# Rescheduling of the conv-channel projections out of the last prompt head into the paged sample attention, with matching PSUM rings, weight loads, page-turn placement and an mLSTM wait

A Trainium2 kernel in raw Bass, reviewed for correctness before it was run.

## The reference

~~~python
import math
import jax
import jax.numpy as jnp
from jax import lax
import numpy as np
D_MODEL = 1024
BATCH = 1
SEQ = 1024
DEPTH = 2
DEC_BATCH = 8
DEC_SEQ = 4
PAST_LEN = 2048
PAGE_SIZE = 128
N_EVEN = (DEPTH + 1) // 2
N_ODD = DEPTH // 2
CONV_CH = D_MODEL // 2
CONV_W = 3
DA_HEADS = 4
DA_DIM = D_MODEL // (4 * DA_HEADS)
DA_WIDTH = 2 * DA_HEADS * DA_DIM
IN0 = 3 * CONV_CH + 3 * DA_WIDTH
ML_HEADS = 4
ML_DIM = D_MODEL // ML_HEADS
ML_CHUNK = 64
IN1 = 4 * D_MODEL + 2 * ML_HEADS
D_FF = -(-8 * D_MODEL // (3 * 256)) * 256
Q_BLOCK = 128
EPS = 1e-6
kernel_name = "hybrid_conv_diffattn_mlstm_decode_step"
def rmsnorm(x, g):
    xf = x.astype(jnp.float32)
    y = xf * lax.rsqrt(jnp.mean(xf * xf, axis=-1, keepdims=True) + EPS)
    return (y * g.astype(jnp.float32)).astype(x.dtype)
def swiglu(x, w_gu, w_down):
    gate, up = jnp.split(x @ w_gu, 2, axis=-1)
    return (jax.nn.silu(gate) * up) @ w_down
def lambda_init(layer):
    return 0.8 - 0.6 * math.exp(-0.3 * layer)
def short_conv(u, conv_w, buf):
    s = u.shape[1]
    ext = jnp.concatenate([buf.astype(u.dtype), u], axis=1)
    y = ext[:, 0:s] * conv_w[0]
    for j in range(1, CONV_W):
        y = y + ext[:, j:j + s] * conv_w[j]
    return y, ext[:, s:]
def diff_attend(q, k, v, mask, lam):
    s = jnp.einsum('bqhcd,bkhcd->bhcqk', q, k).astype(jnp.float32) * (DA_DIM ** -0.5)
    s = jnp.where(mask, s, -jnp.inf)
    p = jax.nn.softmax(s, axis=-1)
    w = p[:, :, 0] - lam * p[:, :, 1]
    return jnp.einsum('bhqk,bkhe->bqhe', w.astype(v.dtype), v)
def mixer_conv_diffattn(u, conv_buf, past_k, past_v, w_in, conv_w, lam_vec, subln_g, w_out, lam_init):
    b, s, _ = u.shape
    proj = u @ w_in
    gate_b, gate_c, xin, q, k, v = jnp.split(
        proj, [CONV_CH, 2 * CONV_CH, 3 * CONV_CH, 3 * CONV_CH + DA_WIDTH, 3 * CONV_CH + 2 * DA_WIDTH], axis=-1)
    conv_y, conv_new = short_conv(gate_c * xin, conv_w, conv_buf)
    y_conv = gate_b * conv_y
    lf = lam_vec.astype(jnp.float32)
    lam = jnp.exp(jnp.sum(lf[0] * lf[1])) - jnp.exp(jnp.sum(lf[2] * lf[3])) + lam_init
    q = q.reshape(b, s, DA_HEADS, 2, DA_DIM)
    k_rows = k.reshape(b, s, DA_HEADS, 2 * DA_DIM)
    v_rows = v.reshape(b, s, DA_HEADS, 2 * DA_DIM)
    if past_k is None:
        keys = k_rows.reshape(b, s, DA_HEADS, 2, DA_DIM)
        n_blk = s // Q_BLOCK
        q_blocks = jnp.moveaxis(q.reshape(b, n_blk, Q_BLOCK, DA_HEADS, 2, DA_DIM), 1, 0)
        k_pos = jnp.arange(s)
        def one_block(args):
            q_blk, i = args
            q_pos = i * Q_BLOCK + jnp.arange(Q_BLOCK)
            return diff_attend(q_blk, keys, v_rows, k_pos[None, :] <= q_pos[:, None], lam)
        attn = lax.map(one_block, (q_blocks, jnp.arange(n_blk)))
        attn = jnp.moveaxis(attn, 0, 1).reshape(b, s, DA_HEADS, 2 * DA_DIM)
    else:
        p = past_k.shape[1]
        keys = jnp.concatenate([past_k.astype(k_rows.dtype), k_rows], axis=1).reshape(b, p + s, DA_HEADS, 2, DA_DIM)
        vals = jnp.concatenate([past_v.astype(v_rows.dtype), v_rows], axis=1)
        mask = jnp.arange(p + s)[None, :] <= (p + jnp.arange(s))[:, None]
        attn = diff_attend(q, keys, vals, mask, lam)
    attn = rmsnorm(attn, subln_g) * (1.0 - lam_init)
    mixed = jnp.concatenate([y_conv, attn.reshape(b, s, DA_WIDTH)], axis=-1) @ w_out
    return mixed, k_rows, v_rows, conv_new
def mlstm_chunkwise(q, k, v, log_i, log_f, c0, n0, m0):
    b, s, h, dh = q.shape
    L = ML_CHUNK if s % ML_CHUNK == 0 else s
    nc = s // L
    def chunks(a):
        a = a.reshape((b, nc, L, h) + a.shape[3:])
        return jnp.moveaxis(jnp.moveaxis(a, 1, 0), 3, 2)
    tri = jnp.tril(jnp.ones((L, L), dtype=bool))
    def step(carry, xs):
        c, n, m = carry
        qi, ki, vi, li, lf = xs
        bc = jnp.cumsum(lf, axis=-1)
        mt = bc + jnp.maximum(m[..., None], lax.cummax(li - bc, axis=2))
        log_d = bc[..., :, None] - bc[..., None, :] + li[..., None, :] - mt[..., :, None]
        dmat = jnp.exp(jnp.where(tri, log_d, -jnp.inf))
        inter = jnp.exp(bc + m[..., None] - mt)
        sqk = jnp.einsum('bhtd,bhsd->bhts', qi, ki) * dmat
        num = inter[..., None] * jnp.einsum('bhtd,bhde->bhte', qi, c) + jnp.einsum('bhts,bhse->bhte', sqk, vi)
        den = inter * jnp.einsum('bhtd,bhd->bht', qi, n) + jnp.sum(sqk, axis=-1)
        h_til = num / jnp.maximum(jnp.abs(den), jnp.exp(-mt))[..., None]
        m_end = mt[..., -1]
        w_end = jnp.exp(bc[..., -1:] - bc + li - m_end[..., None])
        decay = jnp.exp(bc[..., -1] + m - m_end)
        wk = w_end[..., None] * ki
        c_new = decay[..., None, None] * c + jnp.einsum('bhsd,bhse->bhde', wk, vi)
        n_new = decay[..., None] * n + jnp.sum(wk, axis=2)
        return (c_new, n_new, m_end), h_til
    (c, n, m), hs = lax.scan(step, (c0, n0, m0), (chunks(q), chunks(k), chunks(v), chunks(log_i), chunks(log_f)))
    hs = jnp.transpose(hs, (1, 0, 3, 2, 4)).reshape(b, s, h, dh)
    return hs, c, n, m
def mixer_mlstm(u, c0, n0, m0, w_in, b_if, mh_g, w_out):
    b, s, _ = u.shape
    proj = u @ w_in
    q, k, v, o, gates = jnp.split(proj, [D_MODEL, 2 * D_MODEL, 3 * D_MODEL, 4 * D_MODEL], axis=-1)
    gates = gates.astype(jnp.float32) + b_if.astype(jnp.float32)
    log_i = gates[..., :ML_HEADS]
    log_f = jax.nn.log_sigmoid(gates[..., ML_HEADS:])
    def heads(a):
        return a.astype(jnp.float32).reshape(b, s, ML_HEADS, ML_DIM)
    h_til, c, n, m = mlstm_chunkwise(heads(q), heads(k) * (ML_DIM ** -0.5), heads(v), log_i, log_f,
                                     c0.astype(jnp.float32), n0.astype(jnp.float32), m0.astype(jnp.float32))
    hcell = jax.nn.sigmoid(heads(o)) * h_til
    hc = hcell - jnp.mean(hcell, axis=-1, keepdims=True)
    hn = hc * lax.rsqrt(jnp.mean(hc * hc, axis=-1, keepdims=True) + EPS)
    hn = hn.reshape(b, s, D_MODEL) * mh_g.astype(jnp.float32)
    return hn.astype(u.dtype) @ w_out, c, n, m
def trunk(x, state_conv, cache_k, cache_v, page_table, state_C, state_n, state_m, norms,
          w_in0, conv_w0, lam0, subln_g0, w_out0, w_in1, b_if1, mh_g1, w_out1, w_gu, w_down):
    h = x
    ks, vs, convs, cs, ns, ms = [], [], [], [], [], []
    for layer in range(DEPTH):
        j = layer // 2
        g = norms[layer]
        u = rmsnorm(h, g[0])
        if layer % 2 == 0:
            if cache_k is None:
                past_k = None
                past_v = None
            else:
                nb = page_table.shape[0]
                past_k = cache_k[j, page_table].reshape(nb, -1, DA_HEADS, 2 * DA_DIM)
                past_v = cache_v[j, page_table].reshape(nb, -1, DA_HEADS, 2 * DA_DIM)
            mix, k_rows, v_rows, conv_new = mixer_conv_diffattn(
                u, state_conv[j], past_k, past_v, w_in0[j], conv_w0[j], lam0[j], subln_g0[j], w_out0[j],
                lambda_init(layer))
            ks.append(k_rows)
            vs.append(v_rows)
            convs.append(conv_new)
        else:
            mix, c, n, m = mixer_mlstm(u, state_C[j], state_n[j], state_m[j], w_in1[j], b_if1[j], mh_g1[j], w_out1[j])
            cs.append(c)
            ns.append(n)
            ms.append(m)
        h = h + rmsnorm(mix, g[1])
        h = h + rmsnorm(swiglu(rmsnorm(h, g[2]), w_gu[layer], w_down[layer]), g[3])
    return h, jnp.stack(ks), jnp.stack(vs), jnp.stack(convs), jnp.stack(cs), jnp.stack(ns), jnp.stack(ms)
def setup_inputs(seed: int = 0) -> dict:
    key = jax.random.key(seed)
    ks = jax.random.split(key, 24)
    n_pages = PAST_LEN // PAGE_SIZE
    n_used = DEC_BATCH * n_pages
    n_phys = n_used + n_used // 4
    def nrm(k, shape, scale):
        return jax.random.normal(k, shape, jnp.float32) * scale
    return {
        'x_prompt': nrm(ks[0], (BATCH, SEQ, D_MODEL), 1.0),
        'x_sample': nrm(ks[1], (DEC_BATCH, DEC_SEQ, D_MODEL), 1.0),
        'cache_k': nrm(ks[2], (N_EVEN, n_phys, PAGE_SIZE, DA_HEADS, 2 * DA_DIM), 1.0),
        'cache_v': nrm(ks[3], (N_EVEN, n_phys, PAGE_SIZE, DA_HEADS, 2 * DA_DIM), 1.0),
        'state_conv': nrm(ks[4], (N_EVEN, DEC_BATCH, CONV_W - 1, CONV_CH), 1.0),
        'state_C': nrm(ks[5], (N_ODD, DEC_BATCH, ML_HEADS, ML_DIM, ML_DIM), ML_DIM ** -0.5),
        'state_n': nrm(ks[6], (N_ODD, DEC_BATCH, ML_HEADS, ML_DIM), 1.0),
        'state_m': nrm(ks[7], (N_ODD, DEC_BATCH, ML_HEADS), 1.0),
        'page_table': jax.random.permutation(ks[8], n_phys)[:n_used].reshape(DEC_BATCH, n_pages).astype(jnp.int32),
        'norms': 1.0 + nrm(ks[9], (DEPTH, 4, D_MODEL), 0.05),
        'w_in0': nrm(ks[10], (N_EVEN, D_MODEL, IN0), D_MODEL ** -0.5),
        'conv_w0': nrm(ks[11], (N_EVEN, CONV_W, CONV_CH), CONV_W ** -0.5),
        'lam0': nrm(ks[12], (N_EVEN, 4, DA_DIM), 0.1),
        'subln_g0': 1.0 + nrm(ks[13], (N_EVEN, 2 * DA_DIM), 0.05),
        'w_out0': nrm(ks[14], (N_EVEN, D_MODEL, D_MODEL), D_MODEL ** -0.5),
        'w_in1': nrm(ks[15], (N_ODD, D_MODEL, IN1), D_MODEL ** -0.5),
        'b_if1': jnp.concatenate([nrm(ks[16], (N_ODD, ML_HEADS), 0.1),
                                  3.0 + nrm(ks[17], (N_ODD, ML_HEADS), 0.1)], axis=-1),
        'mh_g1': 1.0 + nrm(ks[18], (N_ODD, D_MODEL), 0.05),
        'w_out1': nrm(ks[19], (N_ODD, D_MODEL, D_MODEL), D_MODEL ** -0.5),
        'w_gu': nrm(ks[20], (DEPTH, D_MODEL, 2 * D_FF), D_MODEL ** -0.5),
        'w_down': nrm(ks[21], (DEPTH, D_FF, D_MODEL), D_FF ** -0.5),
    }
def reference(x_prompt, x_sample, cache_k, cache_v, state_conv, state_C, state_n, state_m, page_table,
              norms, w_in0, conv_w0, lam0, subln_g0, w_out0, w_in1, b_if1, mh_g1, w_out1, w_gu, w_down):
    bp = x_prompt.shape[0]
    conv0 = jnp.zeros((N_EVEN, bp, CONV_W - 1, CONV_CH), x_prompt.dtype)
    c0 = jnp.zeros((N_ODD, bp, ML_HEADS, ML_DIM, ML_DIM), jnp.float32)
    n0 = jnp.zeros((N_ODD, bp, ML_HEADS, ML_DIM), jnp.float32)
    m0 = jnp.zeros((N_ODD, bp, ML_HEADS), jnp.float32)
    y_prompt, k_p, v_p, conv_p, c_p, n_p, m_p = trunk(
        x_prompt, conv0, None, None, None, c0, n0, m0, norms,
        w_in0, conv_w0, lam0, subln_g0, w_out0, w_in1, b_if1, mh_g1, w_out1, w_gu, w_down)
    y_sample, k_s, v_s, conv_s, c_s, n_s, m_s = trunk(
        x_sample, state_conv, cache_k, cache_v, page_table, state_C, state_n, state_m, norms,
        w_in0, conv_w0, lam0, subln_g0, w_out0, w_in1, b_if1, mh_g1, w_out1, w_gu, w_down)
    return (y_prompt, y_sample, k_p, v_p, conv_p, c_p, n_p, m_p, k_s, v_s, conv_s, c_s, n_s, m_s)
_drawn_inputs = setup_inputs
def setup_inputs(seed=0):
    import zlib
    import numpy as np
    out = dict(_drawn_inputs(seed))
    spreads = {}
    factors = {}
    for name, (base, spread) in spreads.items():
        noise = np.random.default_rng([zlib.crc32(name.encode()), seed]).standard_normal(out[name].shape)
        drawn = base * np.exp(spread * noise) if base else spread * noise
        out[name] = jnp.asarray(drawn.astype(out[name].dtype))
    for name, factor in factors.items():
        out[name] = (out[name] * factor).astype(out[name].dtype)
    return out
~~~

## The kernel before

This version passed the check below.

Parts that the change does not touch are left out, as marked.

~~~python
import math
from collections import namedtuple
from contextlib import ExitStack
import concourse.bass as bass
from concourse import mybir
F32 = mybir.dt.float32
F16 = mybir.dt.float16
BF16 = mybir.dt.bfloat16
I32 = mybir.dt.int32
ALU = mybir.AluOpType
ACT = mybir.ActivationFunctionType
AX = mybir.AxisListType
ds = bass.ds
P = 128
D = 1024
KD = D // P
SEQ = 1024
NB, NS = 8, 4
TS = NB * NS
T = SEQ + TS
GW = T // 3
NTT = SEQ // P + 1
CH = D // 2
HEADS = 4
HC = CH // P
PAGE = 128
NPG = 16
DFF = 2816
KF = 11
WS = 64.0
EPS = 1e-6
LAM_INIT = 0.8 - 0.6 * math.exp(0.0)
BIG = 1e30
MLD = 256
SCALE_DA = 64 ** -0.5
RING = 16
SLOTS = 3
TG = 2 * TS
HW = T // 4
BLOCK = KD // 2 * P
GWD = 64
# ... lines 42 to 56 left out
def build(nc, x_p, x_s, cache_k, cache_v, state_conv, state_C, state_n, state_m, page_table, norms, w_in0,
# ... lines 58 to 60 left out
    with ctx:
        def sb(name, shape, dt=F32):
            return ctx.enter_context(nc.sbuf_tensor(name, shape, dt))
        def sem(name):
            return ctx.enter_context(nc.semaphore(name))
# ... lines 66 to 85 left out
        ps = ctx.enter_context(nc.psum_tensor("ps", [P, 8, 512], F32))
        GN = lambda layer, which: (layer * 4 + which) * KD
        GM, GS, GC = 64, 72, 73
# ... lines 89 to 111 left out
        BLOCK_AT = [BLOCK * 2 * i + (128 if i > 4 else 0) for i in range(8)]
# ... lines 113 to 158 left out
        GATE_ROWS = 32 + HEADS
# ... lines 160 to 162 left out
        SIX = (0, 1, 2, 3, 4, 5)
# ... lines 164 to 185 left out
        def add_visit(src, kt, role, n=P, k0=0, home=None):
# ... lines 187 to 200 left out
            return v
        def add_unit(v, by, g, col=0, ring=SIX):
            bank = ring[place["at"] % len(ring)]
            place["at"] += 1
# ... lines 205 to 210 left out
            return n
        def add_panel(v, by, ring=SIX):
            return [add_unit(v, by, g, ring=ring) for g in range(3)]
        def load_tile(sp, l):
# ... lines 215 to 242 left out
        def split_hi(act, v):
            kt, n = VISITS[v][1:3]
            act.wait_ge(w_loaded[LOADS[VISITS[v].load].sem], 16 * LOADS[VISITS[v].load].turn)
            if VISITS[v].prev:
                act.wait_ge(unit_done, max(last_unit(w) for w in VISITS[v].prev) + 1)
            if VISITS[v].role[0] == "block":
                if v in made_turn:
# ... lines 250 to 275 left out
        def splits_lo(dve, n):
            for v in split_at.get(n, ()):
                split_lo(dve, v)
        def drained(eng, n):
            eng.wait_ge(evac[UNITS[n].by], UNITS[n].turn)
        def unit_part(pe, n, x, ks):
            v, col, g, bank, prev = UNITS[n][0:5]
# ... lines 283 to 285 left out
            if ks[0] == 0:
                pe.wait_ge(w_ready, v + 1)
                if prev is not None:
                    drained(pe, prev)
            for k in ks:
                for q, (wp, xp) in enumerate(((0, 0), (0, 1), (1, 0))):
# ... lines 292 to 303 left out
        def cols(g):
            return slice(g * GW, (g + 1) * GW)
        def last_unit(v):
            return VISITS[v].units[-1]
        def w_cols(w, col):
            return w.rearrange("(k p) n -> p k n", p=P)[:, :, col]
        def p_cols(w, i):
            return w_cols(w, slice(i * P, i * P + P))
        PASS, WAVE, FFU, QV, WO1 = {}, {}, {}, [], []
        up_unit, gate_unit, before_up, last_up = {}, {}, {}, {}
        casts, cast_of, hid_made = {"n": 0}, {}, {}
# ... lines 315 to 317 left out
        RAW_AT = {"A11": (0, 0), "A12": (1, 0), "A22": (1, 1), "S1": (1, 1), "S3": (0, 1), "S2": (0, 0), "S4": (1, 0)}
# ... lines 319 to 326 left out
        def add_ffn_unit(v, g):
            kind, layer, half_, i = VISITS[v].role
            n = add_unit(v, "dve" if kind == "up" else "act", g)
            if kind == "up":
                before_up[n] = last_up.get(g)
# ... lines 332 to 347 left out
        USE = {"M1": "A11", "M2": "A12", "M3": "S4", "M4": "A22", "M5": "S1", "M6": "S2", "M7": "S3"}
        def add_products(layer, half_, firsts):
# ... lines 350 to 360 left out
            def add_block(p, name, when, load, places):
                use = at[p, [m for m in USE if USE[m] == name][0]]
                v = len(VISITS)
                def ready_at(i):
                    spans = [(BLOCK_AT[i], BLOCK_AT[i] + 2 * BLOCK)]
                    return max([ends[w] if w in ends else last_unit(w) for c, d, w in slot_tenants
                                if c < spans[0][1] and spans[0][0] < d] or [-1])
                fits = [i for i in places if ready_at(i) < when]
# ... lines 369 to 374 left out
            USE_OF = {USE[m]: m for m in USE}
# ... lines 376 to 397 left out
            for p, name in order:
# ... lines 399 to 402 left out
                bank = {"M2": 6, "M5": 4, "M3": 4}.get(name, 2 * (place["pair"] + p & 1))
                by = "act" if name in ("M1", "M6", "M7") or name == "M4" and kind == "gate" else "dve" if name != "M5" else None
                flush()
                turn = 0
                if by:
                    turns[by] += 1
                    turn = turns[by]
                if name in ("M1", "M2", "M5"):
                    events = sorted({holder[b] for b in (bank, bank + 1) if b in holder})
                else:
                    events = [at[p, {"M6": "M1", "M7": "M6", "M4": "M7", "M3": "M7"}[name]]]
                UNITS.append(Unit(visit_of[p, name], 0, None, bank, None, by, turn))
                VISITS[visit_of[p, name]].units.append(n)
                if name in ("M4", "M3", "M2"):
# ... lines 417 to 490 left out
        def add_last_down(layer, b, kept):
            PASS[b], stays = [], {}
            for g in range(3):
                PASS[b].append([])
                for i in range(KD):
                    if i not in stays:
                        v = add_visit(p_cols(w_down[layer, KF * P:2 * KF * P, :], i), KF, ("last", layer, g, i),
                                      home=kept.get(i))
                        if i in kept:
                            stays[i] = v
                    PASS[b][g].append(add_unit(stays.get(i, v), "dve", g))
        def in_col(h, m):
            c0 = (m // 2) * D + (m % 2) * P + h * MLD
            return w_cols(w_in1[0], slice(c0, c0 + P))
        for i in range(HEADS):
            for first, by in ((3 * CH, "act"), (4 * CH, "dve"), (5 * CH, "act")):
                add_panel(add_visit(w_cols(w_in0[0], slice(first + i * P, first + i * P + P)), KD, ("in0",)), by,
                          ring=(6, 7) if i or first == 5 * CH else SIX if first == 3 * CH else (3, 7, 1))
        KEY_UNITS = 9
        stage = 0
        for i in range(HC):
            for first, by in ((CH, "act"), (2 * CH, "dve"), (0, "dve")):
                v = add_visit(w_cols(w_in0[0], slice(first + i * P, first + i * P + P)), KD, ("in0",))
                for g in range(3):
                    add_unit(v, by, g, ring=(6, 7) if i == 0 else ((7, 6) if stage < KEY_UNITS else (2, 7))[stage % 2:stage % 2 + 1])
                    stage += i > 0
        place["at"] = 0
        for i in range(KD):
            add_visit(p_cols(w_out0[0], i), KD, ("out0", i), home=None if i < SLOTS else (10, 8, 9, 21, 22)[i - SLOTS])
        PASS[0] = [[add_unit(WO0 + i, "act", g) for i in range(KD)] for g in range(3)]
        for i in range(SLOTS, KD):
            late[WO0 + i] = PASS[0][0][i - 2]
        wave = [add_ffn_visit(0, 0, i // 2, ("gate", "up")[i % 2], home=(None, None, 26, 27)[i]) for i in range(4)]
        late[wave[2]], late[wave[3]] = PASS[0][2][3], PASS[0][2][6]
        FFU[0], FFU[1] = [], []
        early_q = []
        add_ffn(0, 0, wave, [lambda j=j: early_q.append(add_visit(in_col(0, j), KD, ("qkvo", 0, j), home=26 + j))
                             for j in range(2)])
        add_last_down(0, 1, {4: 21})
        GATES = add_visit(w_cols(w_in1[0], slice(4 * D, 4 * D + 2 * HEADS)), KD, ("gates",), n=2 * HEADS)
        QV.append(early_q + [add_visit(in_col(0, 2), KD, ("qkvo", 0, 2))])
        place["at"] = 0
        WAVE[1] = [add_unit(v, by, g) for g in range(3)
                   for v, by in ((GATES, "act"), (QV[0][0], "act"), (QV[0][1], "act"), (QV[0][2], "dve"))]
        for m in range(3, 8):
            QV[0].append(add_visit(in_col(0, m), KD, ("qkvo", 0, m)))
            add_panel(QV[0][m], "dve" if m == 3 else "act")
        late[QV[0][3]] = WAVE[1][8]
        holder_of_0 = holder[0]
        for h in range(1, HEADS):
            QV.append([])
            for m in range(8):
                QV[h].append(add_visit(in_col(h, m), KD, ("qkvo", h, m)))
                add_panel(QV[h][m], "dve" if m in (2, 3) else "act", ring=(6, 7))
        wave = {}
        for i in range(KD):
            WO1.append(add_visit(p_cols(w_out1[0, 0:6 * P, :], i), 6, ("out1", i)))
            add_panel(WO1[i], "act", ring=(6, 7))
            if i in (4, 5, 6):
                wave[i - 3] = add_ffn_visit(1, 0, (i - 3) // 2, ("gate", "up")[(i - 3) % 2], home=(8, 9, 27)[i - 4])
# ... lines 551 to 553 left out
        place["at"] = 0
        PASS[2] = [[add_unit(WO1B[i // 4], "act" if g else "dve", g, col=i % 4) for i in range(KD)] for g in range(3)]
        add_ffn(1, 2, [wave[i] for i in range(4)])
        late[wave[0]], late[wave[0] + 1] = PASS[2][2][0], WAVE[2][8]
        add_last_down(1, 3, {4: 21, 6: 26})
        END = len(VISITS)
        split_at, at = {}, 0
        for v in range(2, END):
            for w in VISITS[v].prev:
                at = max(at, last_unit(w) + 1)
            at = max(at, late.get(v, 0))
            assert at <= VISITS[v].units[0]
# ... lines 566 to 574 left out
        POOL_LO = (1, 3, 5)
# ... lines 576 to 584 left out
        AHEAD = 6
# ... lines 586 to 626 left out
        NORMS = (((0, 1), (0, 2)), ((0, 3), (1, 0)), ((1, 1), (1, 2)), ((1, 3),))
        PART_TURN = {(1, gg): gg for gg in range(6)}
# ... lines 629 to 761 left out
        PASS_ACT = ((2, 2, 1, 0, 1, 2, 2, 1), (2, 2, 1, 2, 1, 1, 1, 1))
        PASS_DVE = ((3, 2, 0, 0, 0, 2, 2, 1), (3, 2, 0, 0, 2, 1, 1, 1))
        SUM_AT, OUT_AT = (4, 3), 4
# ... lines 765 to 773 left out
        def act_last_units(act, b, g):
            for i, n in enumerate(PASS[b][g]):
                splits_hi(act, n)
                if UNITS[n].by == "act":
                    act.wait_ge(unit_done, n + 1)
                    act.activation(ybuf[:, i, cols(g)], ps[:, UNITS[n].bank, 0:GW], ACT.Copy, scale=1 / WS).then_inc(
# ... lines 780 to 782 left out
                if not (b < 2 and g and i in (SUM_AT[b] - 1, SUM_AT[b])):
                    splits_hi(act, n + 1)
                drained(act, n)
                act_square(act, 3 * b + g, i)
                if (b, g) == (3, 2):
# ... lines 788 to 790 left out
        def dve_last_units(dve, b, g):
            for i, n in enumerate(PASS[b][g]):
                splits_lo(dve, n)
                if UNITS[n].by == "dve":
                    y, x = ybuf[:, i, cols(g)], ps[:, UNITS[n].bank, 0:GW]
                    dve.wait_ge(unit_done, n + 1)
# ... lines 797 to 1014 left out
        def dve_product(dve, n, later):
# ... lines 1016 to 1026 left out
            if name in ("M2", "M3"):
                first = name == "M2"
                drained(dve, extra["m1" if first else "m6"])
                dve.tensor_tensor(out, x, keep[not first], ALU.add).then_inc(evac["dve"], 1)
            if name == "M7":
                drained(dve, n)
                dve.tensor_tensor(out, ps[:, 4:6, 0:HW], out, ALU.add).then_inc(evac["dve"], 1)
            if kind == "up":
# ... lines 1035 to 1089 left out
        def act_ffn(act, units_):
            pending = []
            for n in units_:
# ... lines 1093 to 1102 left out
                if kind == "up":
                    drained(act, n)
                    act.activation(hid[:, 0, i, cols(g)], hidf[:, cols(g)], ACT.Copy).then_inc(hid_hi, 1)
                else:
                    act.wait_ge(unit_done, n + 1)
                if kind == "gate":
                    if before_up[n] is not None:
                        drained(act, before_up[n])
                    if n in guard:
                        act.wait_ge(hid_ready, guard[n])
# ... lines 1113 to 1119 left out
        def dve_ffn(dve, units_):
# ... lines 1121 to 1125 left out
            for n in units_:
# ... lines 1127 to 1136 left out
                if kind == "up":
                    dve.wait_ge(unit_done, n + 1)
                    drained(dve, gate_unit[layer, half_, i, g])
                    if n in guard:
                        dve.wait_ge(hid_ready, guard[n])
# ... lines 1142 to 1151 left out
        OUT_TILES = ((0, 1), (2, 3, 4), (5, 6, 7, 8))
# ... lines 1153 to 1172 left out
        END_TILES = (8, 5, 6, 7)
# ... lines 1174 to 1219 left out
        u_row = u.rearrange("p l k t -> p (l k t)").bitcast(F32).rearrange("p (a t) -> p a t", t=T)
        ring = hT[:, :, :].rearrange("p a t -> p (a t)")[:, 0:RING * CH].rearrange("p (r c) -> p r c", r=RING)
        prob = [arena[:, 20 + i, 0:SEQ] for i in range(4)]
        prob_t = [arena[:, 24 + i, 0:SEQ] for i in range(2)]
# ... lines 1224 to 1243 left out
        Q_ROWS = (10, 12, 13, 14)
# ... lines 1245 to 1252 left out
        O_BANK = (6, 3)
        UNITS_OF_KEYS = VISITS[CXB + 3].units[0] + KEY_UNITS // 2 * 2
# ... lines 1255 to 1282 left out
        o_done, o_ev = sem("o_done"), sem("o_ev")
        oz_in, oz_out, os_ready, os_t = sem("oz_in"), sem("oz_out"), sem("os_ready"), sem("os_t")
        os_hi, os_lo = sem("os_hi"), sem("os_lo")
        x_moved = sem("x_moved")
        spilled, restored = sem("spilled"), sem("restored")
        def act_proj0(act, v0, v1_):
            later = None
            for n in range(VISITS[v0].units[0], VISITS[v1_].units[-1] + 1):
                v, g, bank = UNITS[n].visit, UNITS[n].g, UNITS[n].bank
                h, m = v // 3, v % 3
                splits_hi(act, n)
                if later is not None:
                    drained(act, later)
                    if UNITS[later].visit == CXB + 5:
                        act.wait_ge(rows_saved, 32)
                    act.activation(mix[:, 0, UNITS[later].visit // 3 - HEADS, cols(UNITS[later].g)],
                                   y_b[:, cols(UNITS[later].g)], ACT.Copy).then_inc(yb_hi, 1)
                later = n if v >= CXB and m == 2 else None
                if v >= CXB + 2 and g == 1:
                    load_tile(act, v + 4)
                yield
                if v < CXB and m != 1:
                    act.wait_ge(unit_done, n + 1)
                    act.activation((qT if m == 0 else vT)[:, h, cols(g)], ps[:, bank, 0:GW], ACT.Copy,
                                   scale=(SCALE_DA if m == 0 else 1.0) / WS).then_inc(evac["act"], 1)
                if v >= CXB and m == 0:
                    act.wait_ge(unit_done, n + 1)
                    act.wait_ge(gate_c_used, h - HEADS)
                    act.activation(gate_c[:, cols(g)], ps[:, bank, 0:GW], ACT.Copy, scale=1 / WS).then_inc(
                        evac["act"], 1)
                yield
            if later is not None:
                drained(act, later)
                act.activation(mix[:, 0, UNITS[later].visit // 3 - HEADS, cols(UNITS[later].g)],
                               y_b[:, cols(UNITS[later].g)], ACT.Copy).then_inc(yb_hi, 1)
        def dve_proj0(dve, chain, v0, v1_):
            later = None
# ... lines 1320 to 1341 left out
            for n in range(VISITS[v0].units[0], VISITS[v1_].units[-1] + 1):
                v, g, x = UNITS[n].visit, UNITS[n].g, ps[:, UNITS[n].bank, :]
                h, m = (v - CXB) // 3 if v >= CXB else v // 3, v % 3
                if v >= CXB and m == 2 and g == 0:
                    if h == 0:
                        dve.wait_ge(q_copied, 2 * NB)
                    chain.sync()
                    chain.mark(dve.tensor_copy(conv_new[:, h, 0:2], conv_p_in[:, SEQ:SEQ + 2]))
                    chain.mark(dve.tensor_copy(conv_new[:, h, 2:2 + 2 * NB].rearrange("p (b t) -> p b t", b=NB),
                                               conv_s_in[:, :, 4:6]))
                if v >= CXB and m == 2:
                    tap(h, 0, g)
                yield
                splits_lo(dve, n)
                if later is not None:
                    low(later)
                    later = None
                if v < CXB and m == 1:
                    dve.wait_ge(unit_done, n + 1)
                    dve.tensor_scalar(kT[:, h, cols(g)], x[:, 0:GW], 1 / WS, None, ALU.mult).then_inc(evac["dve"], 1)
                if v >= CXB and m == 1:
                    if v == CXB + 1 and g == 0:
                        chain.mark(dve.memset(conv_in[:, 0:2], 0.0))
                    if g == 0:
                        chain.mark(dve.tensor_copy(conv_s_in[:, :, 0:2],
                                                   stT[:, h, :].rearrange("p (b t) -> p b t", b=NB)))
                    dve.wait_ge(unit_done, n + 1)
                    drained(dve, VISITS[v - 1].units[g])
                    w = min(GW, SEQ - g * GW)
                    ins = dve.scalar_tensor_tensor(conv_p_in[:, 2 + g * GW:2 + g * GW + w], x[:, 0:w], 1 / WS,
# ... lines 1372 to 1378 left out
                    if g == 2:
                        drained(dve, n)
                if v >= CXB and m == 2:
                    chain.sync()
                    tap(h, 1, g)
                    chain.sync()
                    tap(h, 2, g)
                    chain.sync()
                    if g == 2:
                        dve.wait_ge(gate_c_used, h + 1)
                    if g == 0:
                        dve.wait_ge(yb_hi, 3 * h)
                        dve.wait_ge(mix_ready, 3 * h)
                    dve.wait_ge(unit_done, n + 1)
                    dve.scalar_tensor_tensor(y_b[:, cols(g)], x[:, 0:GW], 1 / WS, conv_y[:, cols(g)],
                                             ALU.mult, ALU.mult).then_inc(evac["dve"], 1)
                    later = n
                yield
            if later is not None:
                drained(dve, later)
                low(later)
        LAST_FILL = ((0,) + (1, 0, 1, 0, 1) + (1, 0) * 3 + (0, 1) + (1, 0, 0) * 3 + (1, 1, 0))
        HEAD_FILL = (0,) + (1,) * 5 + (1, 0) * 3 + (1, 1) + (1, 1, 0) * 4
        def group_at(i, part_):
            return i if i < 4 else 4 + 2 * (i - 4) + part_
        def score_cols(i, c):
            if i < 4:
                return ps[:, i % 2 + 2 * c, :]
            return flat(2 * c, 1024)
        def next_scores(h, i):
            if i == 7:
                return [(h + 1, 0), (h + 1, 1)] if h < HEADS - 1 else []
            return [(h, i + 2)] if i < 2 else [(h, i + 1)] if i > 2 else []
        def pe_scores(pe, h, i):
            if i == 0:
                drained(pe, last_unit(3 * h))
                drained(pe, last_unit(3 * h + 1))
            pe.wait_ge(p_ready, 16 * h + (0, 0, 2, 4, 8, 10, 12, 14)[i])
            w = (i + 1) * P
            for j in range(0, w, 512):
# ... lines 1419 to 1439 left out
        def pe_head(pe, h):
# ... lines 1441 to 1443 left out
            yield
            drained(pe, last_unit(3 * h + 2))
            pe.wait_ge(pt_ev["act"], 8 * h)
            pe.wait_ge(pt_ev["dve"], 4 * h)
# ... lines 1448 to 1595 left out
        def dve_turn(dve, q):
# ... lines 1597 to 1600 left out
            dve.transpose(turned[q // 4 % 2][:, q % 4, :],
                          ring[:, f % RING:f % RING + 2, :].rearrange("p r c -> p (r c)")).then_inc(page_used, 2)
        def dve_head(dve, chain, h):
            if h == 0:
# ... lines 1605 to 1619 left out
            dve.wait_ge(v_ev, 3 * h + 3)
            dve.tensor_copy(kv_s_nat[0][:, h, :], ps[0:TS, 4, P:2 * P]).then_inc(k_ev, 1)
            dve_mixed(dve, chain, h, 1)
            yield
            for half_ in range(2):
                if h:
                    dve_tail(dve, h - 1, half_)
                yield
            for i in range(8):
                for which in next_scores(h, i):
                    dve_maxima(dve, *which)
                yield
                if i >= 4:
                    w = (i - 3) * P
                    dve.wait_ge(pt_t, 12 * h + group_at(i, 1) + 1)
                    dve.wait_ge(pv_done, 8 * h + i - 1)
                    dve.tensor_copy(prob_t[i % 2][:, 512:512 + w], ps[:, 4, 0:w]).then_inc(pt_ev["dve"], 1)
                    yield
                if h == HEADS - 1 and i == 7:
                    dve_turn(dve, 0)
                if i < 7:
                    for hh, ii in next_scores(h, i):
                        dve_mixed(dve, chain, hh, ii)
                yield
        def pool_queries(pool, chain):
            pool.wait_ge(s_done, 16 * (HEADS - 1))
            drained(pool, last_unit(3 * HEADS - 3))
            chain.link(pool.memset(arena[:, Q_ROWS[0], 0:SEQ], 0.0))
            for b in range(NB):
                for c in range(2):
                    n = 8 * (b % 4) + 4 * c
                    pool.tensor_copy(q_blk[64 * c:64 * c + 64, :, b, n:n + NS],
                                     qT[64 * c:64 * c + 64, :, SEQ + NS * b:SEQ + NS * b + NS]).then_inc(q_copied, 1)
            pool.wait_ge(q_copied, 2 * NB)
            for s_ in range(1, 4):
                cut = P - 32 * s_
                pool.dma_start(arena[0:cut, Q_ROWS[s_], 0:SEQ], arena[32 * s_:P, Q_ROWS[0], 0:SEQ]).then_inc(q_ready, 16)
                pool.dma_start(arena[cut:P, Q_ROWS[s_], 0:SEQ], arena[0:32 * s_, Q_ROWS[0], 0:SEQ]).then_inc(q_ready, 16)
        SAMPLE_FILL = ((1, 1, 0)
                       + ((0, 0, 0, 1) + (0, 0, 0, 2)) * 3 + (0, 0, 0, 1) + (0, 0, 0, 3)
                       + ((0, 0, 0, 2) + (0, 0, 0, 1)) * 2 + (0, 0, 0, 1) * 3 + (0, 0, 0, 0)
                       + (0, 0, 0, 1) + (0, 0, 0, 2) * 14 + (0, 0, 0, 3)
                       + (1, 2, 1))
        def load_page(eng, f):
            cache, b, p = (cache_k, cache_v)[f // (NB * NPG)], f // NPG % NB, f % NPG
            page = eng.value_load(page_ids[0:1, b * NPG + p:b * NPG + p + 1], min_val=0,
                                 max_val=cache_k.shape[1] - 1)
            if f >= RING:
                eng.wait_ge(page_used, f - RING + 1)
            eng.dma_start(ring[:, f % RING, :], cache[0, ds(page, 1), :, :, :].rearrange("a t h e -> (a t) (h e)")
                         ).then_inc(page_loaded[f % RING // 2], 16)
        def sp_samples(sp):
            for f in range(RING, 2 * NB * NPG, 4):
                load_page(sp, f)
                load_page(sp, f + 1)
        def pe_samples(pe):
            def page_ready(f):
                pe.wait_ge(page_loaded[f % RING // 2], 32 * (f // RING + 1))
            yield
            for half_ in range(2):
# ... lines 1680 to 1718 left out
            def values(q):
# ... lines 1720 to 1723 left out
                for e in range(2):
                    f, p = NB * NPG + 2 * q + e, (2 * q + e) % NPG
                    page_ready(f)
                    for h in range(HEADS):
                        n = 16 * h + NS * b
                        ins = pe.matmul(ps[32 * h:32 * h + NS, O_BANK[r_], b * P:(b + 1) * P],
                                        wt_rows[r_][p // 4][:, p % 4, n:n + NS],
                                        ring[:, f % RING, h * P:(h + 1) * P], start=(p == 0), stop=False,
                                        skip_group_check=True)
                    ins.then_inc(page_used, 1)
# ... lines 1734 to 1824 left out
        def dve_samples(dve, chain):
# ... lines 1826 to 1882 left out
            for q in range(128):
# ... lines 1884 to 1887 left out
                if q == 62:
                    drained(dve, UNITS_OF_KEYS - 1)
                    dve.memset(ps[:, O_BANK[0], :], 0.0).then_inc(o_zero, 1)
                if q in (31, 63):
# ... lines 1892 to 1950 left out
        gate_rows = nc.dram_tensor("gate_rows", (2, HEADS, T), F32, kind="Internal").ap()
        decays = nc.dram_tensor("decays", (HEADS, 16), F32, kind="Internal").ap()
# ... lines 1953 to 1957 left out
        spill = nc.dram_tensor("h_spill", (P, KD, T), F32, kind="Internal").ap()
# ... lines 1959 to 1996 left out
        def act_first_heads(act):
            act.wait_ge(gate_loaded, 32)
            for n in WAVE[1]:
                role, g, bank = VISITS[UNITS[n].visit].role, UNITS[n].g, UNITS[n].bank
                splits_hi(act, n)
                if UNITS[n].by == "act":
                    act.wait_ge(unit_done, n + 1)
                if role[0] == "gates":
# ... lines 2005 to 2012 left out
        def dve_first_heads(dve):
            for n in WAVE[1]:
                splits_lo(dve, n)
                if UNITS[n].by == "dve":
                    dve.wait_ge(unit_done, n + 1)
                    dve.tensor_scalar(k1[:, 0, cols(UNITS[n].g)], ps[:, UNITS[n].bank, 0:GW], MLD ** -0.5 / WS, None,
# ... lines 2019 to 2039 left out
        def dve_gates(dve, chain):
            dve_gate_zeros(dve, chain)
            yield
            drained(dve, last_unit(GATES))
            dve.scalar_tensor_tensor(fa, fx, -1.0, fx, ALU.mult, ALU.max).then_inc(r_dve, 1)
            yield
# ... lines 2046 to 2089 left out
        def qkvo_units(h):
            return range(VISITS[QV[h][0 if h else 3]].units[0], last_unit(QV[h][7]) + 1)
        def act_qkvo(act, h):
            for n in qkvo_units(h):
# ... lines 2094 to 2119 left out
        def pe_halves(pe, units_, x):
            for n in units_:
# ... lines 2122 to 2125 left out
                yield
        WO1_UNITS = range(VISITS[WO1[0]].units[0], last_unit(WO1[7]) + 1)
        def act_wo1a(act):
            for n in WO1_UNITS:
# ... lines 2130 to 2141 left out
        BETWEEN = (1,) * 12 + (2,) * 9 + (1,) * 8 + (3, 3, 4)
# ... lines 2143 to 2203 left out
        def pe_chunk(pe, h):
# ... lines 2205 to 2250 left out
                                        cs[b + r_][:, k, :], start=False, stop=(b == NB - 2 and k == 1),
                                        skip_group_check=True)
                        if k:
                            ins.then_inc(inter_done, 1)
                pe.wait_ge(wkb_ready, NB // 2 * h + b // 2 + 1)
                if b == 0:
                    pe.wait_ge(state_ready, 8 * h + 8)
                else:
                    pe.wait_ge(cs_ready, NB * h + b)
                for k in range(2):
                    for r_ in range(2):
                        row = slice(TS * r_, TS * (r_ + 1))
                        ins = pe.matmul(ps[:, 2 + 2 * r_ + k, 0:ML1], wk_b[b // 2 % 2][row, k * P:(k + 1) * P],
                                        vn[row, 8, :], start=True, stop=True)
                        if k:
                            ins.then_inc(ups_done, 1)
            pe.wait_ge(hn_half, h)
            pe.wait_ge(hn_done, h)
            drained(pe, last_unit(QV[h][7]))
            drained(pe, last_unit(QV[h][3]))
            for t in range(5):
                if t:
                    pe.wait_ge(kn_ev, 5 * h + t)
                tokens(t, k1, 4, kn_t)
                if t:
                    pe.wait_ge(vn_ev, 10 * h + t)
                tokens(t, v1, 5, vn_t)
                yield
            yield
            pe.wait_ge(vn_ev, 10 * h + 5)
            output_tokens(0)
            yield
            output_tokens(1)
            yield
            output_tokens(2)
            yield
            for c in range(NTT):
                w = P if c < NTT - 1 else TS
                for k in range(2):
                    ins = pe.matmul(ps[0:w, c // 4, (c % 4) * P:(c % 4) * P + w], k1[:, k, c * P:c * P + w],
                                    q1[:, k, c * P:c * P + w], start=(k == 0), stop=(k == 1))
            ins.then_inc(st_done, 1)
            yield
            for t in (3, 4):
                output_tokens(t)
                yield
            update(0)
            yield
            for c in range(8):
# ... lines 2300 to 2461 left out
        def pe_mlstm(pe):
# ... lines 2463 to 2469 left out
            pe.wait_ge(hn_done, HEADS)
            drained(pe, last_unit(WO1[7]))
        def dve_mlstm(dve, chain):
            for _ in dve_qkvo(dve, 0, dve_gates(dve, chain)):
# ... lines 2474 to 2483 left out
        def _(sp):
# ... lines 2485 to 2493 left out
            sp.dma_start(sc_nat, state_conv.rearrange("a b t c -> (a b t) c")).then_inc(gain_loaded, 16)
            sp.dma_start(n_rows, state_n.rearrange("a b h (k p) -> (a b h k) p", p=P)).then_inc(gain_loaded, 16)
            for v in range(2):
                load_tile(sp, v)
            sp.dma_start(lam_rows, lam0.rearrange("a f d -> a (f d)").partition_broadcast(P)).then_inc(lam_loaded, 16)
            sp.dma_start(page_ids[:, :], page_table.rearrange("(a b) n -> a (b n)", a=1)).then_inc(ids_loaded, 16)
            sp.dma_start(b_if[:, :], b_if1.rearrange("a (g h) -> h (a g)", g=2),
                         allow_slow_non_contiguous=True).then_inc(gate_loaded, 16)
            sp.dma_start(m_prev[:, 8:16], state_m.rearrange("a b h -> h (a b)"),
                         allow_slow_non_contiguous=True).then_inc(gate_loaded, 16)
            for v in range(2, 5):
                load_tile(sp, v)
            sp.wait_ge(ids_loaded, 16)
            sp.wait_ge(x_moved, 16)
            sp.wait_ge(t_ready, KD)
            for f in range(RING):
                if f // 2 % 2 == 0:
                    load_page(sp, f)
            for v in range(5, CXB + 6):
                load_tile(sp, v)
            sp_samples(sp)
            for l in range(WO0 + 4, len(LOADS)):
                load_tile(sp, l)
            for n, tt in enumerate((0, 1, 2, 3, 4) + END_TILES):
                w = P if tt < NTT - 1 else TS
                sp.wait_ge(y_ev, n + 1)
                if tt == 7:
                    sp.wait_ge(x_ev, NTT + 1)
                dst = y_p[0, tt * P:tt * P + w, :] if tt < NTT - 1 else y_s.rearrange("b t d -> (b t) d")
                sp.dma_start(dst, out_rows(tt)[0:w, :]).then_inc(out_done, 16)
            sp.wait_ge(out_done, 16 * NTT)
        @block.gpsimd
        def _(pool):
            chain = Chain(pool, pool_c)
            chain.link(pool.memset(ident[:], 0.0))
            chain.link(pool.affine_select(out=ident[:, :], in_=ident[:, :], compare_op=ALU.not_equal, fill=1.0, base=0,
                                          pattern=[[-1, P]], channel_multiplier=1))
# ... lines 2531 to 2534 left out
            chain.sync()
            def where(t, op, fill, base, pattern, by):
                chain.link(pool.affine_select(out=t, in_=t, compare_op=op, fill=fill, base=base, pattern=pattern,
                                              channel_multiplier=by))
            where(ident_b[:, :], ALU.not_equal, 1.0, 0, [[-1, P]], 1)
            where(causal[:, :], ALU.is_ge, -BIG, 0, [[-1, P]], 1)
# ... lines 2541 to 2600 left out
            def broadcast(h):
                pool.dma_start(m_bc, gate_rows[0, h:h + 1, :].partition_broadcast(P)).then_inc(m_loaded, 16)
                pool.dma_start(i_bc, gate_rows[1, h:h + 1, :].partition_broadcast(P)).then_inc(i_loaded, 16)
            pool.wait_ge(unit_done, last_unit(QV[0][1]) + 1)
            pool.wait_ge(m_stored, 80)
            pool.dma_start(d_all, decays.rearrange("h n -> (h n)").rearrange("(a h n) -> a h n", a=1, h=HEADS)
# ... lines 2607 to 2654 left out
        def _(act):
# ... lines 2656 to 2679 left out
            for h in range(HEADS - 1):
                woven(act_head(act, h), act_proj0(act, 3 * h + 3, 3 * h + 5), HEAD_FILL)
            channels = act_proj0(act, CXB, WO0 - 1)
            woven(act_head(act, HEADS - 1), channels, LAST_FILL, whole=False)
            woven(act_samples(act), channels, SAMPLE_FILL)
            act_boundary(act, 0, act_ffn(act, WAVE[0]))
# ... lines 2686 to 2694 left out
        def _(dve):
# ... lines 2696 to 2728 left out
            for h in range(HEADS - 1):
                woven(dve_head(dve, chain, h), dve_proj0(dve, chain, 3 * h + 3, 3 * h + 5), HEAD_FILL)
            channels = dve_proj0(dve, chain, CXB, WO0 - 1)
            woven(dve_head(dve, chain, HEADS - 1), channels, LAST_FILL, whole=False)
            woven(dve_samples(dve, chain), channels, SAMPLE_FILL)
            dve.wait_ge(misc_t, 2)
# ... lines 2735 to 2746 left out
        def _(pe):
# ... lines 2748 to 2773 left out
            for h in range(HEADS - 1):
                woven(pe_head(pe, h), pe_halves(pe, range(9 * h + 9, 9 * h + 18), u), HEAD_FILL)
            channels = pe_halves(pe, range(3 * CXB, 3 * WO0), u)
            woven(pe_head(pe, HEADS - 1), channels, LAST_FILL, whole=False)
            woven(pe_samples(pe), channels, SAMPLE_FILL)
            pe_passes(pe, 0, mix)
# ... lines 2780 to 2790 left out
INS = ["x_prompt", "x_sample", "cache_k", "cache_v", "state_conv", "state_C", "state_n", "state_m", "page_table",
       "norms", "w_in0", "conv_w0", "lam0", "subln_g0", "w_out0", "w_in1", "b_if1", "mh_g1", "w_out1", "w_gu", "w_down"]
OUTS = [(1, SEQ, D), (NB, NS, D), (1, 1, SEQ, HEADS, P), (1, 1, SEQ, HEADS, P), (1, 1, 2, CH),
        (1, 1, HEADS, MLD, MLD), (1, 1, HEADS, MLD), (1, 1, HEADS), (1, NB, NS, HEADS, P), (1, NB, NS, HEADS, P),
        (1, NB, 2, CH), (1, NB, HEADS, MLD, MLD), (1, NB, HEADS, MLD), (1, NB, HEADS)]
def kernel(**inputs):
# ... lines 2797 to 2802 left out
    for name in INS:
        a = np.ascontiguousarray(inputs[name])
        arrays[f"in_{name}"] = a
        args.append(nc.dram_tensor(f"in_{name}", a.shape, mybir.dt.from_np(a.dtype), kind="ExternalInput").ap())
    for i, shape in enumerate(OUTS):
        args.append(nc.dram_tensor(f"out_{i}", shape, F32, kind="ExternalOutput").ap())
# ... lines 2809 to 2812 left out
~~~

## The change

The conv-channel projections no longer share the last prompt head. All of them are woven into the paged sample attention, with the key phase holding channel 0 plus six further units and the value phase holding the rest on banks 7 and 2. Two weight loads move from the SP queue to the ACT queue so that SP reaches the cache pages sooner, and the first key page pair is turned earlier. In the mLSTM, heads after the first start their key and value token transposes before the output-gate evacuation ends.

~~~diff
--- before.py
+++ after.py
@@ -505,15 +505,15 @@
         for i in range(HEADS):
             for first, by in ((3 * CH, "act"), (4 * CH, "dve"), (5 * CH, "act")):
                 add_panel(add_visit(w_cols(w_in0[0], slice(first + i * P, first + i * P + P)), KD, ("in0",)), by,
                           ring=(6, 7) if i or first == 5 * CH else SIX if first == 3 * CH else (3, 7, 1))
-        KEY_UNITS = 9
+        KEY_UNITS = 6
         stage = 0
         for i in range(HC):
             for first, by in ((CH, "act"), (2 * CH, "dve"), (0, "dve")):
                 v = add_visit(w_cols(w_in0[0], slice(first + i * P, first + i * P + P)), KD, ("in0",))
                 for g in range(3):
-                    add_unit(v, by, g, ring=(6, 7) if i == 0 else ((7, 6) if stage < KEY_UNITS else (2, 7))[stage % 2:stage % 2 + 1])
+                    add_unit(v, by, g, ring=(6, 7) if i == 0 else ((7, 6) if stage < KEY_UNITS else (7, 2))[stage % 2:stage % 2 + 1])
                     stage += i > 0
         place["at"] = 0
         for i in range(KD):
             add_visit(p_cols(w_out0[0], i), KD, ("out0", i), home=None if i < SLOTS else (10, 8, 9, 21, 22)[i - SLOTS])
@@ -1297,9 +1297,9 @@
                         act.wait_ge(rows_saved, 32)
                     act.activation(mix[:, 0, UNITS[later].visit // 3 - HEADS, cols(UNITS[later].g)],
                                    y_b[:, cols(UNITS[later].g)], ACT.Copy).then_inc(yb_hi, 1)
                 later = n if v >= CXB and m == 2 else None
-                if v >= CXB + 2 and g == 1:
+                if v >= CXB and g == 1:
                     load_tile(act, v + 4)
                 yield
                 if v < CXB and m != 1:
                     act.wait_ge(unit_done, n + 1)
@@ -1396,9 +1396,9 @@
                 yield
             if later is not None:
                 drained(dve, later)
                 low(later)
-        LAST_FILL = ((0,) + (1, 0, 1, 0, 1) + (1, 0) * 3 + (0, 1) + (1, 0, 0) * 3 + (1, 1, 0))
+        LAST_FILL = (0,) * 26
         HEAD_FILL = (0,) + (1,) * 5 + (1, 0) * 3 + (1, 1) + (1, 1, 0) * 4
         def group_at(i, part_):
             return i if i < 4 else 4 + 2 * (i - 4) + part_
         def score_cols(i, c):
@@ -1634,9 +1634,9 @@
                     dve.wait_ge(pt_t, 12 * h + group_at(i, 1) + 1)
                     dve.wait_ge(pv_done, 8 * h + i - 1)
                     dve.tensor_copy(prob_t[i % 2][:, 512:512 + w], ps[:, 4, 0:w]).then_inc(pt_ev["dve"], 1)
                     yield
-                if h == HEADS - 1 and i == 7:
+                if h == HEADS - 1 and i == 3:
                     dve_turn(dve, 0)
                 if i < 7:
                     for hh, ii in next_scores(h, i):
                         dve_mixed(dve, chain, hh, ii)
@@ -1655,11 +1655,11 @@
                 cut = P - 32 * s_
                 pool.dma_start(arena[0:cut, Q_ROWS[s_], 0:SEQ], arena[32 * s_:P, Q_ROWS[0], 0:SEQ]).then_inc(q_ready, 16)
                 pool.dma_start(arena[cut:P, Q_ROWS[s_], 0:SEQ], arena[0:32 * s_, Q_ROWS[0], 0:SEQ]).then_inc(q_ready, 16)
         SAMPLE_FILL = ((1, 1, 0)
-                       + ((0, 0, 0, 1) + (0, 0, 0, 2)) * 3 + (0, 0, 0, 1) + (0, 0, 0, 3)
-                       + ((0, 0, 0, 2) + (0, 0, 0, 1)) * 2 + (0, 0, 0, 1) * 3 + (0, 0, 0, 0)
-                       + (0, 0, 0, 1) + (0, 0, 0, 2) * 14 + (0, 0, 0, 3)
+                       + (0, 0, 0, 2) * 7 + (0, 0, 0, 3)
+                       + (0, 0, 0, 2) * 4 + (0, 0, 0, 1) * 3 + (0, 0, 0, 0)
+                       + (0, 0, 0, 1) + (0, 0, 0, 2) * 9 + (0, 0, 0, 3) * 6
                        + (1, 2, 1))
         def load_page(eng, f):
             cache, b, p = (cache_k, cache_v)[f // (NB * NPG)], f // NPG % NB, f % NPG
             page = eng.value_load(page_ids[0:1, b * NPG + p:b * NPG + p + 1], min_val=0,
@@ -2265,9 +2265,9 @@
                         if k:
                             ins.then_inc(ups_done, 1)
             pe.wait_ge(hn_half, h)
             pe.wait_ge(hn_done, h)
-            drained(pe, last_unit(QV[h][7]))
+            drained(pe, last_unit(QV[h][5 if h else 7]))
             drained(pe, last_unit(QV[h][3]))
             for t in range(5):
                 if t:
                     pe.wait_ge(kn_ev, 5 * h + t)
@@ -2277,8 +2277,9 @@
                 tokens(t, v1, 5, vn_t)
                 yield
             yield
             pe.wait_ge(vn_ev, 10 * h + 5)
+            drained(pe, last_unit(QV[h][7]))
             output_tokens(0)
             yield
             output_tokens(1)
             yield
@@ -2508,9 +2509,9 @@
             sp.wait_ge(t_ready, KD)
             for f in range(RING):
                 if f // 2 % 2 == 0:
                     load_page(sp, f)
-            for v in range(5, CXB + 6):
+            for v in range(5, CXB + 4):
                 load_tile(sp, v)
             sp_samples(sp)
             for l in range(WO0 + 4, len(LOADS)):
                 load_tile(sp, l)
~~~

## The check

The check is the build for the chip, then a run in the instruction-level simulator with its race detector on. The run must end, and the outputs must be finite and agree with the reference within bounds. The ways it can end:

A. it passes
B. a data race: two accesses to the same memory (SBUF, PSUM or DRAM) that nothing orders, a PSUM bank conflict among them
C. a semaphore race: a wait that different increments can meet, or an increment or clear that is not ordered with a wait and can change what the wait sees
D. deadlock or hang: instructions wait on each other for ever, whether the build finds the cycle, the simulator stops, or the run times out
E. NaN or inf turns up in an output or on the way
F. wrong values: finite, but they differ from the reference by more than the check allows
G. a read of memory that was never written or still holds another tile's data, or an access out of bounds
H. the build refuses the kernel: no space, an operand or instruction that the hardware rules do not allow, or a check of the builder such as low-precision accumulation
I. the chip stops the program with an error

## The review, before the run

**Weave counts.** `LAST_FILL` had 26 entries summing to 12 and now has 26 zeros. `SAMPLE_FILL` keeps 134 entries (3 + 128 + 3). The 36 channel units need 72 half steps. The old plan gave 12 + 60 = 72. The new plan gives 2 + 17 + 11 + 37 + 4 = 71, one short. `act_proj0` and `dve_proj0` also have code after their last yield, so `woven` must already exhaust the second generator when `whole` is true. The missing half then runs at the end on PE, ACT and DVE alike. Only an exact-count assertion inside `woven` would refuse it.

**Bank 6.** By q=59 the new plan has run 2 + 17 + 11 = 30 halves. That is 15 units: nine of channel 0 and stages 0 to 5, which equals `KEY_UNITS = 6`. Stages 0 to 5 take banks 7,6,7,6,7,6. `UNITS_OF_KEYS - 1` is stage 5, on bank 6, evacuated by DVE. At q=62 DVE executes `drained(dve, UNITS_OF_KEYS - 1)` after it has already issued that evacuation, so it does not wait on itself. No later channel unit takes bank 6, so the memset and the value accumulation own it.

**Bank 2.** The old first use was stage 10, half 38, at q=71. The new first use is stage 7, half 32. Counting 30, then one half at q=67 and two at q=71, this is also q=71. PE reaches bank 2 at the same point of the sample program, so the waits that protected the score readers still stand before it. The `(7, 2)` order alternates cleanly after stage 5. Out-projection units on bank 2 wait for the recorded `prev`, now stage 25. `place["at"] = 0` follows, so later rings do not shift.

**Weight loads.** SP now loads up to CXB+3. ACT loads v+4 from v=CXB, covering CXB+4 to CXB+15 = WO0+3, and SP resumes at `WO0 + 4`. Each load is issued exactly once. As two raw slots rotate, load CXB+4 needs the split of CXB+2. That split should fall about two visits before its use, ahead of unit 37 where ACT issues the load. SP no longer waits on a split woven into the sample phase before serving pages, which removes a possible cycle.

**Channel ordering.** The gate, `yb_hi`, `mix_ready`, `rows_saved` and `q_copied` waits stay inside the channel streams. Running channels later than the last head only relaxes their overlap with it. The visible waits of the last head concern units up to 35, which finish with head 2.

**mLSTM.** Visits 2,3 are k, 4,5 are v, 6,7 are o. `tokens` reads `k1` and `v1`, covered by the drains of `QV[h][5]` and `QV[h][3]`. For h>0 the units use `ring=(6, 7)`, so banks 4 and 5 are not theirs. Head 0 uses the six-bank ring and keeps the drain of visit 7. That drain now also precedes `output_tokens(0)` and the later `q1` matmuls. Banks 4 and 5 were last written at the end of the previous head's `pe_chunk`. `hn_half` and `hn_done` must cover their readers, and the dropped wait could have helped only through ACT order.

**Least trusted.** `dve_turn(dve, 0)` moves from i==7 to i==3. At i==7 DVE had waited for all twelve prompt transposes (`group_at(7, 1) + 1` = 12), so `prob` rows 20 to 23 were free. At i==3 they are live. If `turned[0]` row 0 lies in those rows, this is a race. The `Q_ROWS` reuse after `s_done` suggests qT in rows 8–11 and kT in 12–15. That makes rows 16–19 the finished vT rows. The pages are loaded early and `page_used` still rises by 2.

**Numerics.** No arithmetic, dtype or shape changes.

Chances: A 0.69, B 0.13, C 0.02, D 0.06, E 0.01, F 0.02, G 0.02, H 0.04, I 0.01.

Forecast: A

## The result

The version deadlocked.

~~~text
DeadlockException: Deadlock detected!
simulate(): machine quiescent with 14 timeline(s) still parked — deadlock:
  core 0 I-10690: parked on SemWait { wait: SyncWait { sync_type: semaphore, id: 127, ant_name: Some("rs_out0"), wait_mode: sem_ge_imm, wait_value: Some(4), wait_reg: None }, receive_overhead_ns: 7 }
  core 0 I-10692: parked on DeviceAcquire { device: Engine { engine: DVE, component: WAIT_STAGE }, role: OTHER, parts: DeviceParts { mask: 65535, mode: 0 } }
  core 0 I-10694: parked on DeviceAcquire { device: Engine { engine: DVE, component: WAIT_STAGE }, role: OTHER, parts: DeviceParts { mask: 65535, mode: 0 } }
  core 0 I-10695: parked on DeviceAcquire { device: Engine { engine: DVE, component: WAIT_STAGE }, role: OTHER, parts: DeviceParts { mask: 65535, mode: 0 } }
  core 0 I-10697: parked on DeviceAcquire { device: Engine { engine: DVE, component: WAIT_STAGE }, role: OTHER, parts: DeviceParts { mask: 65535, mode: 0 } }
  core 0 I-10699: parked on DeviceAcquire { device: Engine { engine: DVE, component: WAIT_STAGE }, role: OTHER, parts: DeviceParts { mask: 65535, mode: 0 } }
  core 0 I-10700: parked on DeviceAcquire { device: Engine { engine: DVE, component: WAIT_STAGE }, role: OTHER, parts: DeviceParts { mask: 65535, mode: 0 } }
  core 0 I-10702: parked on DeviceAcquire { device: Engine { engine: DVE, component: WAIT_STAGE }, role: OTHER, parts: DeviceParts { mask: 65535, mode: 0 } }
  core 0 I-10704: parked on DeviceAcquire { device: Engine { engine: DVE, component: WAIT_STAGE }, role: OTHER, parts: DeviceParts { mask: 65535, mode: 0 } }
  core 0 I-19381: parked on SemWait { wait: SyncWait { sync_type: semaphore, id: 155, ant_name: Some("mix_ready"), wait_mode: sem_ge_imm, wait_value: Some(12), wait_reg: None }, receive_overhead_ns: 12 }
  core 0 I-2045: parked on SemWait { wait: SyncWait { sync_type: semaphore, id: 103, ant_name: Some("w_ready"), wait_mode: sem_ge_imm, wait_value: Some(33), wait_reg: None }, receive_overhead_ns: 0 }
  core 0 I-4675: parked on SemWait { wait: SyncWait { sync_type: semaphore, id: 120, ant_name: Some("sq_ready"), wait_mode: sem_ge_imm, wait_value: Some(26), wait_reg: None }, receive_overhead_ns: 8 }
  core 0 I-6162: parked on SemWait { wait: SyncWait { sync_type: semaphore, id: 104, ant_name: Some("unit_done"), wait_mode: sem_ge_imm, wait_value: Some(89), wait_reg: None }, receive_overhead_ns: 8 }
  core 0 I-6164: parked on DeviceAcquire { device: Engine { engine: Activation, component: WAIT_STAGE }, role: OTHER, parts: DeviceParts { mask: 65535, mode: 0 } }
[cut]
~~~

## The repair

A later version passed the same check. Against the failing version:

~~~diff
--- before.py
+++ after.py
@@ -1650,19 +1650,19 @@
                     n = 8 * (b % 4) + 4 * c
                     pool.tensor_copy(q_blk[64 * c:64 * c + 64, :, b, n:n + NS],
                                      qT[64 * c:64 * c + 64, :, SEQ + NS * b:SEQ + NS * b + NS]).then_inc(q_copied, 1)
             pool.wait_ge(q_copied, 2 * NB)
             for s_ in range(1, 4):
                 cut = P - 32 * s_
                 pool.dma_start(arena[0:cut, Q_ROWS[s_], 0:SEQ], arena[32 * s_:P, Q_ROWS[0], 0:SEQ]).then_inc(q_ready, 16)
                 pool.dma_start(arena[cut:P, Q_ROWS[s_], 0:SEQ], arena[0:32 * s_, Q_ROWS[0], 0:SEQ]).then_inc(q_ready, 16)
         SAMPLE_FILL = ((1, 1, 0)
-                       + (0, 0, 0, 2) * 7 + (0, 0, 0, 3)
+                       + (0, 0, 0, 2) * 7 + (0, 0, 0, 4)
                        + (0, 0, 0, 2) * 4 + (0, 0, 0, 1) * 3 + (0, 0, 0, 0)
                        + (0, 0, 0, 1) + (0, 0, 0, 2) * 9 + (0, 0, 0, 3) * 6
                        + (1, 2, 1))
         def load_page(eng, f):
             cache, b, p = (cache_k, cache_v)[f // (NB * NPG)], f // NPG % NB, f % NPG
             page = eng.value_load(page_ids[0:1, b * NPG + p:b * NPG + p + 1], min_val=0,
                                  max_val=cache_k.shape[1] - 1)
             if f >= RING:
                 eng.wait_ge(page_used, f - RING + 1)
~~~

## Why

The fault is in the new `SAMPLE_FILL`. The channel projections cover twelve visits of three units, 36 units. `act_proj0` and `dve_proj0` yield twice per unit, 72 yields. Both also have code after the last yield. In `dve_proj0` that is `if later is not None: drained(dve, later)` and then `low(later)`. In `act_proj0` it is the last copy into `mix`, which increments `yb_hi`.

Before the change, `LAST_FILL` summed to 12 and `SAMPLE_FILL` to 60, giving 72. After it, `LAST_FILL` is all zeros and `SAMPLE_FILL` sums to 2 + 17 + 11 + 37 + 4 = 71.

The body of `woven` is left out, but the runs bound it. The old version needed the tail and passed, so a listed sum of 72 gave at least 73 resumptions. The new version did not reach the tail, so 71 gave at most 72. The two together point to exactly one resumption beyond the table.

With 72 resumptions, PE completes the second half of channel unit 71. DVE evacuates unit 71 into `y_b`, sets `later`, and stops at its last yield. `low(71)` is never issued, and neither is ACT's last `yb_hi` copy.

The message fits. The line `dve.wait_ge(mix_ready, 3 * h)` shows three increments per channel, so four channels make 12. A wait for `mix_ready` of 12 is parked; by its high instruction number it belongs to PE. The unit numbers say where. Units 0–35 are q, k and v, 36–71 are the channels, and `PASS[0]` starts at 72. ACT is parked on `unit_done` 89, which is unit 88 = `PASS[0][2][0]`, the first unit of column group 2. Unit 71 is also group 2, of the last channel.

In code order, PE runs `woven(pe_samples(pe), channels, SAMPLE_FILL)` and then `pe_passes(pe, 0, mix)`. There it finishes groups 0 and 1 and waits before group 2. DVE runs its own `woven` over `dve_samples`, where `low(71)` should have come, then, by this reading, goes on and parks on `rs_out0`, a wait that stands in omitted lines. This is not a cycle of two live instructions. On the count above, the twelfth increment is in no engine's program. The other parked waits (`rs_out0`, `w_ready` 33, `sq_ready` 26) are taken to be downstream of the stalled group. Their producers are in omitted lines.

The repair changes one entry, `(0, 0, 0, 3)` to `(0, 0, 0, 4)`, so the sum is 72 again. The generators then reach their tails, ACT makes the last `mix` copy and DVE issues `low(71)`. This is a cure, because the missing instructions now exist. The place of the extra step within the table is a scheduling choice; other places were not run.

The rest of the change stayed in the version that passed, including `KEY_UNITS = 6`, the `(7, 2)` ring, the weight-load split between SP and ACT, `dve_turn` at `i == 3`, and the moved `drained(pe, last_unit(QV[h][7]))`. None of these caused the deadlock.

The evidence does not settle how `woven` makes its closing resumption, or which instruction increments `rs_out0`.

## On a chip

Yes: on the count above, the increment that PE waits for is not in the program, so a chip would also wait until the runtime times out. This rests on the code and on the Trainium skill, "Debugging Trainium Hangs", which lists unsatisfiable semaphore waits among the causes of a hang; no chip run is shown.

## The review in hindsight

The review found the exact number: "The new plan gives 2 + 17 + 11 + 37 + 4 = 71, one short." It also saw that both generators have code after the last yield.

The step that went wrong is "so `woven` must already exhaust the second generator when `whole` is true". The body of `woven` is not printed. The passing version proved only that a sum of 72 brings at least one further resumption. Running to exhaustion and a single closing step fit that equally well. The review considered only an assertion as a way for the shortfall to matter.

The visible tables pointed to an exact contract. `HEAD_FILL` sums to 18, which is nine units times two, and the old `LAST_FILL` plus `SAMPLE_FILL` summed to exactly 72. Stopping one resumption early leaves out `low(later)` for unit 71 and one of the twelve `mix_ready` increments that the out-projection needs. That gives D, which got 0.06.

The place named least trusted, `dve_turn` at `i == 3`, was harmless: the repaired version keeps it and passes.

## What to carry to other kernels

When a table of step counts drives a generator that emits instructions, add the table up again after every edit and compare it, together with any steps that the driver adds itself, with the generator's yields plus its tail. A sum one short can drop the code after the last yield, and with it an increment that another engine waits for. If the driver's body is not in view, a passing version shows only that its own count was enough, not that the driver tolerates a smaller one.
